# A change to a kernel

A Trainium2 kernel in Tile. Each change is traced through the code before it is run; then its result is given, and at the end why.

## The inputs

From the reference program:

~~~python
D_MODEL = 1024
BATCH = 1
SEQ = 128
DEPTH = 2
DEC_BATCH = 1
DEC_SEQ = 512
PAST_LEN = 128
GRID_W = 64
HEAD_DIM = 64
N_EVEN = (DEPTH + 1) // 2
N_ODD = DEPTH // 2
H_A = 8
Q_RANK = 256
KV_RANK = 128
NOPE_A = 64
ROPE_A = 32
V_A = 64
QK_A = NOPE_A + ROPE_A
H_B = 8
NA_ROWS = 8
NA_COLS = 16
H_C = 8
KV_C = 2
H_D = 8
KV_D = 2
SWA_HALF = 128
QBLOCK = 128
ROPE_THETA = 10000.0
EPS = 1e-6
NEG_INF = -1e30
EVEN_SPLITS = (Q_RANK, KV_RANK, ROPE_A, H_A * V_A, H_B * HEAD_DIM, H_B * HEAD_DIM, H_B * HEAD_DIM, H_B * HEAD_DIM)
EVEN_IN = sum(EVEN_SPLITS)
EVEN_MIX = H_A * V_A + H_B * HEAD_DIM
ODD_SPLITS = (H_C * HEAD_DIM, KV_C * HEAD_DIM, KV_C * HEAD_DIM, H_C * HEAD_DIM, H_D * HEAD_DIM, KV_D * HEAD_DIM, KV_D * HEAD_DIM, H_D * HEAD_DIM)
ODD_IN = sum(ODD_SPLITS)
ODD_MIX = H_C * HEAD_DIM + H_D * HEAD_DIM
kernel_name = 'hybrid_diffusion_prefix_trunk_step'
~~~

The reference program's inputs, by name, type and shape:

~~~text
x_prompt: float32 [1, 128, 1024]
x_sample: float32 [1, 512, 1024]
cache_mla_ckv: float32 [1, 1, 128, 128]
cache_mla_krope: float32 [1, 1, 128, 32]
cache_na_k: float32 [1, 1, 8, 128, 64]
cache_na_v: float32 [1, 1, 8, 128, 64]
cache_gqa_k: float32 [1, 1, 2, 128, 64]
cache_gqa_v: float32 [1, 1, 2, 128, 64]
cache_swa_k: float32 [1, 1, 2, 128, 64]
cache_swa_v: float32 [1, 1, 2, 128, 64]
c: float32 [1, 1024]
c_ctx: float32 [1024]
norm_g: float32 [2, 1024]
w_mod: float32 [2, 1024, 3072]
b_mod: float32 [2, 3072]
w_in_even: float32 [1, 1024, 2976]
mla_qa_g: float32 [1, 256]
w_q_up: float32 [1, 256, 768]
mla_kva_g: float32 [1, 128]
w_kv_up: float32 [1, 128, 1024]
mla_q_g: float32 [1, 96]
mla_k_g: float32 [1, 96]
na_q_g: float32 [1, 64]
na_k_g: float32 [1, 64]
na_rpb: float32 [1, 8, 15, 31]
w_out_even: float32 [1, 1024, 1024]
w_in_odd: float32 [1, 1024, 2560]
gqa_q_g: float32 [1, 64]
gqa_k_g: float32 [1, 64]
swa_q_g: float32 [1, 64]
swa_k_g: float32 [1, 64]
swa_sink: float32 [1, 8]
w_out_odd: float32 [1, 1024, 1024]
~~~

## The kernel

This version passes the check below. Parts that the changes do not touch are left out, as marked.

~~~python
from contextlib import ExitStack
import numpy as np
import concourse.bass as bass
import concourse.tile as tile
from concourse import mybir
from concourse._compat import with_exitstack
F32 = mybir.dt.float32
F32R = mybir.dt.float32r
AF = mybir.ActivationFunctionType
OP = mybir.AluOpType
AX = mybir.AxisListType
PSUM = bass.MemoryType.PSUM
DRAM = bass.MemoryType.DRAM
# ... lines 14 to 19 stand in the diff
R_QA, R_KVA, R_NAK, R_MQ, R_MK = 0, 256, 384, 512, 576
R_GQ, R_GK, R_SQ, R_SK, R_SINK, N_ROWS = 640, 768, 896, 1024, 1152, 1160
@with_exitstack
def trunk_kernel(ctx: ExitStack, tc: tile.TileContext, a: dict):
    nc = tc.nc
    V, S, G, T = nc.vector, nc.scalar, nc.gpsimd, nc.tensor
    dma = nc.sync.dma_start
    def pool(name, side="left", bufs=1, space=None):
        kw = dict(name=name, bufs=bufs, reuse_waits="tile")
        if space is not None:
            kw["space"] = space
        else:
            kw["side"] = side
        return tc.alloc_tile_pool(**kw)
    psum = pool("psum", space=PSUM)
    def ps_s():
        return psum.tile([128, 2, 512], F32, tag="S", name="ps_s", bufs=2)
    def ps_t():
        return psum.tile([128, 512], F32, tag="T", name="ps_t", bufs=4)
    def ps_o():
# ... lines 40 to 45 stand in the diff
    wp = pool("wp")
    ident = const.tile([128, 128], F32, name="ident")
    cols = const.tile([128, N_COLS], F32, name="cols")
    cT = const.tile([128, 8, 2], F32, name="cT")
    sel = const.tile([128, 2], F32, name="sel")
    sc = const.tile([128, 8, 32], F32, name="sc")
    bs1 = const.tile([128, 16], F32, name="bs1")
    modS = const.tile([128, 2, 8, 2], F32, name="modS")
    modB = const.tile([128, 2, 8, 2], F32, name="modB")
    modG = const.tile([128, 2, 8, 2], F32, name="modG")
    gcol = const.tile([128, 4], F32, name="gcol")
    S.preload_act_table_set("natural_log_exp_and_others")
    dma(out=cT, in_=a["cT"])
    dma(out=cols, in_=a["cols"])
    dma(out=ident, in_=a["ident"])
    dma(out=sel, in_=a["sel"])
    V.memset(sc, 0.0)
    ce = const.tile([128, 8, 2], F32, name="ce")
    S.activation(out=ce, in_=cT, func=AF.Exp, scale=-1.0)
    V.tensor_scalar(out=ce, in0=ce, scalar1=1.0, scalar2=None, op0=OP.add)
    V.reciprocal(out=ce, in_=ce)
    V.tensor_tensor(out=sc[:, :, 0:2], in0=cT, in1=ce, op=OP.mult)
    for l in range(2):
        V.tensor_scalar(out=bs1[:, 8 * l:8 * l + 8], in0=cols[:, C_B + 24 * l + 8:C_B + 24 * l + 16],
                        scalar1=1.0, scalar2=None, op0=OP.add)
    V.tensor_scalar(out=gcol[:, 0:1], in0=cols[:, C_NAQ:C_NAQ + 1], scalar1=-(64 ** -0.5), scalar2=None, op0=OP.mult)
    V.tensor_scalar(out=gcol[:, 1:2], in0=cols[:, C_NAK:C_NAK + 1], scalar1=1.0, scalar2=None, op0=OP.mult)
    V.tensor_scalar(out=gcol[:, 2:3], in0=cols[:, C_MQ:C_MQ + 1], scalar1=-(96 ** -0.5), scalar2=None, op0=OP.mult)
    V.tensor_scalar(out=gcol[:, 3:4], in0=cols[:, C_MK:C_MK + 1], scalar1=1.0, scalar2=None, op0=OP.mult)
# ... lines 75 to 77 left out
        S.activation(out=y, in_=x, func=AF.Ln)
        S.activation(out=y, in_=y, func=AF.Exp, scale=-0.5)
        V.scalar_tensor_tensor(out=t, in0=y, scalar=-0.5, in1=y, op0=OP.mult, op1=OP.mult)
        V.tensor_tensor(out=t, in0=t, in1=x, op=OP.mult)
        V.scalar_tensor_tensor(out=y, in0=t, scalar=1.5, in1=y, op0=OP.add, op1=OP.mult)
        return y
    def rstd(p, ss, n, d, nm):
        r = p.tile([128, n], F32, tag="rs" + nm, name="rs", bufs=2)
        V.tensor_scalar(out=r, in0=ss, scalar1=1.0 / d, scalar2=EPS, op0=OP.mult, op1=OP.add)
        return rsqrt(p, r, n, nm)
    def seg(src, off, n, nseg=1, stride=0):
        X = src.shape[1]
        def f(k):
            return bass.AP(tensor=src.tensor, offset=src.offset + k * 128 * X + off,
                           ap=[[X, 128], [stride, nseg], [1, n]])
# ... lines 93 to 95 left out
    for p in range(4):
        chunks["BP%d" % p] = (seg(we, 928 + 128 * p, 128, 4, 512), 4, 128)
    chunks["GA"] = (seg(we, 416, 512), 1, 512)
    chunks["E0"] = (seg(we, 0, 416), 1, 416)
    chunks["C1"] = (seg(wo, 0, 256, 2, 512), 2, 256)
    chunks["GC"] = (seg(wo, 768, 512), 1, 512)
    chunks["C2"] = (seg(wo, 256, 256, 2, 1536), 2, 256)
    chunks["D1"] = (seg(wo, 1280, 512), 1, 512)
    chunks["GD"] = (seg(wo, 2048, 512), 1, 512)
# ... lines 105 to 112 stand in the diff
        i = st["load"]
        if i >= len(pieces):
            return
        st["load"] += 1
        c, k = pieces[i]
        f, ns, n = chunks[c]
        t = wp.tile([128, 512], F32, tag="raw", name="raw", bufs=NRAW)
        dma(out=t[:, 0:ns * n].rearrange("p (s n) -> p s n", s=ns), in_=f(k))
        raws[i] = t
    def split_w(dst_hi, dst_lo, src, i):
        S.activation(out=dst_hi, in_=src, func=AF.Copy)
        (V if i % 2 else G).tensor_tensor(out=dst_lo, in0=src, in1=f32(dst_hi), op=OP.subtract)
    wextra = []
    def wtile():
# ... lines 127 to 132 left out
        return wp.tile([128, 2, 512], F32R, tag="W", name="W", bufs=NW)
    def conv():
        i = st["conv"]
        if i >= len(pieces):
            return
        st["conv"] += 1
        c, k = pieces[i]
        _, ns, n = chunks[c]
        w = ns * n
        t = wtile()
        r = raws.pop(i)
        split_w(t[:, 0, 0:w], t[:, 1, 0:w], r[:, 0:w], i)
        W[c, k] = t
        load_raw()
    PASS = ((0, 0), (0, 1), (1, 0))
    def wmod_load(p, l, c0s, n, bufs):
        t = p.tile([128, 8, len(c0s) * n], F32, tag="wm", name="wm", bufs=bufs)
        src = a["w_mod"]
        for i, c0 in enumerate(c0s):
# ... lines 152 to 160 left out
        S.activation(out=out, in_=ps[:, 0:n], func=AF.Copy)
# ... lines 162 to 164 left out
        V.tensor_scalar(out=modS[:, l, j, :], in0=ps[:, 0:2], scalar1=bs1[:, 8 * l + j:8 * l + j + 1],
                        scalar2=cols[:, C_G + 8 * l + j:C_G + 8 * l + j + 1], op0=OP.add, op1=OP.mult)
        V.tensor_scalar(out=modB[:, l, j, :], in0=ps[:, 2:4], scalar1=cols[:, C_B + 24 * l + j:C_B + 24 * l + j + 1],
                        scalar2=None, op0=OP.add)
# ... lines 169 to 184 left out
    def xrow(x, t, perm):
        if t == 4:
            return a["x_prompt"]
        src = a["x_sample"]
        if perm:
            return bass.AP(tensor=src.tensor, offset=src.offset + 16 * t * D, ap=[[D, 16], [64 * D, 8], [1, D]])
        return src[128 * t:128 * t + 128, :]
    def norm_rows(p, x):
        j = p.tile([128, 1024], F32, tag="junk", name="junk", bufs=1)
        ss = p.tile([128, 1], F32, tag="nss", name="nss", bufs=2)
        S.activation(out=j, in_=x, func=AF.Square, accum_out=ss)
        r = rstd(p, ss, 1, D, "n")
        V.tensor_scalar(out=x, in0=x, scalar1=r, scalar2=None, op0=OP.mult)
    def h_evac(hT, l, j, n0, n, ps, p, v):
        sc_, sh_ = modS[:, l, j, v:v + 1], modB[:, l, j, v:v + 1]
        hi, lo = hT[:, j, 0, n0:n0 + n], hT[:, j, 1, n0:n0 + n]
        S.activation(out=hi, in_=ps, func=AF.Identity, scale=sc_, bias=sh_)
        t = p.tile([128, 512], F32, tag="h32", name="h32", bufs=2)
        V.tensor_scalar(out=t[:, 0:n], in0=ps, scalar1=sc_, scalar2=sh_, op0=OP.mult, op1=OP.add)
        G.tensor_tensor(out=lo, in0=t[:, 0:n], in1=f32(hi), op=OP.subtract)
    def tok_units(hT, t, c, c0, c1, getps, post, last):
        box = {}
        def unit(k0):
            def f():
                if k0 == 0:
                    box["ps"] = getps()
                ps = box["ps"]
                for k in (k0, k0 + 1):
                    for i, (x, y) in enumerate(PASS):
                        T.matmul(ps[:, 0:c1 - c0], lhsT=hT[:, k, x, 128 * t:128 * t + 128],
                                 rhs=W[c, k][:, y, c0:c1], start=(k == 0 and i == 0), stop=(k == 7 and i == 2))
                if last:
                    conv()
                    conv()
                if k0 == 6:
# ... lines 220 to 226 stand in the diff
                if hf == 0 and k0 == 0:
                    box["g"] = dst()
                if k0 == 0:
                    box["ps"] = ps_c()
                ps, g = box["ps"], box["g"]
                for k in (k0, k0 + 1):
                    for i, (x, y) in enumerate(PASS):
                        T.matmul(ps[:, 0:320], lhsT=W[c, k][:, x, c0:c0 + 128],
                                 rhs=hT[:, k, y, 320 * hf:320 * hf + 320],
                                 start=(k == 0 and i == 0), stop=(k == 7 and i == 2))
                if last and hf == 1:
                    conv()
# ... lines 239 to 245 stand in the diff
                    V.tensor_tensor(out=gs, in0=ps[:, 0:320], in1=e, op=OP.mult)
            return f
        return [(6 * 320 / 2.4, unit(hf, k)) for hf in range(2) for k in (0, 2, 4, 6)]
    filler = []
    credit = [0.0]
    def fill(ns):
        credit[0] += ns
        while filler and credit[0] > 0:
            c, f = filler.pop(0)
            f()
            credit[0] -= c
    def drain():
        fill(1e9)
        credit[0] = 0.0
    def emit(units):
        for _, f in units:
            f()
    evn = [0]
    def copy_ps(out, in_):
        evn[0] += 1
        if evn[0] % 2:
            V.tensor_copy(out, in_)
        else:
            S.activation(out=out, in_=in_, func=AF.Copy)
    def softmax_fin(P, den, n, w):
        V.reciprocal(out=den, in_=den)
        G.tensor_tensor(out=P, in0=P, in1=den[:, :, None].to_broadcast([128, n, w]), op=OP.mult)
# ... lines 273 to 279 left out
    def band_pair(p, Q, KH, KL, Vt, nb, sink, y, g, perm, budget, mid=None):
# ... lines 281 to 283 left out
        def scores(j):
# ... lines 285 to 296 left out
            P = p.tile([128, 2, 512], F32, tag="P", name="P", bufs=3)
            m = p.tile([128, 2], F32, tag="m", name="m", bufs=4)
            den = p.tile([128, 2], F32, tag="den", name="den", bufs=4)
            if j < 4:
                n0 = BANDS[j][3]
                for e in range(2):
                    V.tensor_tensor_reduce(out=P[:, e, 0:w], in0=s[:, e, 0:w], in1=nb[e][:, n0:n0 + w], scale=1.0,
                                           scalar=3e38 if sink is None else sink[e][1], op0=OP.add, op1=OP.min,
                                           accum_out=m[:, e:e + 1])
                src = P
            else:
# ... lines 308 to 311 left out
                src = s
            for e in range(2):
                S.activation(out=P[:, e, 0:w], in_=src[:, e, 0:w], func=AF.Exp, scale=-1.0, bias=m[:, e:e + 1],
                             accum_out=den[:, e:e + 1])
# ... lines 316 to 343 left out
        def out():
            o = ps_o()
            parts = (("c", 0, 2, 0), ("c", 11, 2, 256), (0, 1, 2, 0), (1, 2, 3, 0), (2, 6, 3, 128), (3, 10, 2, 256))
# ... lines 347 to 373 left out
    class Full:
        def __init__(self, p, npair, prep, score, Vt, y, gates, perm, budget, glist=None, g0=0):
# ... lines 376 to 381 left out
        def s_step(self, h, t):
# ... lines 383 to 385 left out
            P = p.tile([128, 640], F32, tag="P", name="P", bufs=4)
# ... lines 387 to 389 left out
            S.activation(out=P.rearrange("p (u n) -> p u n", u=2), in_=s[:, :, 0:320], func=AF.Exp, scale=-1.0, bias=m,
                         accum_out=den)
# ... lines 392 to 394 left out
        def p_step(self, i):
# ... lines 396 to 399 left out
            P = p.tile([128, 2, 128], F32, tag="Pp", name="Pp", bufs=1)
# ... lines 401 to 403 left out
            for e in range(2):
                S.activation(out=P[:, e, :], in_=s[:, e, 0:128], func=AF.Exp, scale=-1.0, bias=m[:, e:e + 1],
                             accum_out=den[:, e:e + 1])
            softmax_fin(P, den, 2, 128)
            self.Pp[i] = P
        def t_step(self, h, t):
# ... lines 410 to 413 left out
            P = self.P[h, t]
# ... lines 415 to 423 left out
        def pt_step(self, i):
            p = self.p
            P = self.Pp.pop(i)
# ... lines 427 to 443 left out
        def run(self):
            steps = []
            for i in range(self.npair):
                steps += [(2 * i, t) for t in range(4)] + [("p", i)] + [(2 * i + 1, t) for t in range(4)]
            LAG = 2
            self.prep(0)
            self.prep(1)
            for n in range(len(steps) + LAG):
                if n < len(steps):
                    x = steps[n]
                    if x[0] == "p":
                        self.p_step(x[1])
                    else:
                        self.s_step(*x)
                        if x[1] == 0 and 0 < x[0] < 2 * self.npair - 1:
                            self.prep(x[0] + 1)
                fill(self.budget)
                if n >= LAG:
                    x = steps[n - LAG]
                    if x[0] == "p":
                        self.pt_step(x[1])
                    else:
                        self.t_step(*x)
                        if x[0] % 2 and x[1] == 3:
                            fill(self.budget)
                            self.out(x[0] // 2)
    def hi_lo(p, hi, lo, src, gain=None):
# ... lines 471 to 476 left out
    def acopy(out, in_, gain=None):
        if gain is None:
            S.activation(out=out, in_=in_, func=AF.Copy)
        else:
            S.activation(out=out, in_=in_, func=AF.Copy, scale=gain)
    def lo_of(out, src, hi, gain=None):
# ... lines 483 to 492 left out
    def k_dup(K, e, dst, src, gain=None):
        a0, a1 = 64 * e, 64 * e + 64
        gn = None if gain is None else gain[a0:a1]
        for h0 in (0, 64):
            acopy(dst(K[h0:h0 + 64]), src[a0:a1], gn)
    def transposes(ps, srcs):
        for i, s in enumerate(srcs):
            w = s.shape[1]
            T.transpose(ps[0:w, 128 * i:128 * i + 128], s, ident)
    y0 = pool("y0", side="right")
    hp = pool("hT0", side="right")
    hT = hp.tile([128, 8, 2, 640], F32R, name="hT")
    yAt = y0.tile([128, 4, 640], F32, name="yAt")
# ... lines 506 to 512 stand in the diff
        gB.append(bp.tile([128, 640], F32, tag="gB", name="gB", bufs=2))
        return gB[-1]
    def new_gA():
        gA.append(ga.tile([128, 640], F32, tag="gA", name="gA", bufs=4))
        return gA[-1]
    sp = pool("start")
# ... lines 519 to 525 left out
        dma(out=x, in_=xrow(None, t, True))
# ... lines 527 to 549 left out
    def start_proj(j):
        for i, (x, y) in enumerate(PASS):
            for t in range(5):
                T.matmul(accs[t][:, 0:384], lhsT=hT[:, j, x, 128 * t:128 * t + 128], rhs=W["BP0", j][:, y, 0:384],
                         start=(j == 0 and i == 0), stop=(j == 7 and i == 2), skip_group_check=True)
    for j in range(8):
        ms = start_mod(j)
        start_h(j, ms)
        conv()
        if j + 3 < 8:
            start_load(j + 3)
        if j > 0:
            start_proj(j - 1)
    start_proj(7)
# ... lines 564 to 569 stand in the diff
    maskB = bp.tile([128, 896], F32, name="maskB")
    nakrow = bp.tile([128, 128], F32, name="nakrow")
    rows = a["rows"]
    def brow(t, r0, n):
        dma(out=t, in_=bass.AP(tensor=rows.tensor, offset=rows.offset + r0, ap=[[0, 128], [1, n]]))
    dma(out=naK, in_=a["nakT"])
    dma(out=naV, in_=a["nav"])
    dma(out=maskB, in_=a["maskB"])
    brow(nakrow, R_NAK, 128)
# ... lines 579 to 582 left out
    def b_post(p):
        def f(t, ps):
            S.activation(out=vv[p][:, t, :], in_=ps[:, 256:384], func=AF.Copy)
            q = qk[p][:, t, :]
            V.tensor_copy(q, ps[:, 0:256])
            sq = bp.tile([128, 256], F32, tag="sq", name="sq", bufs=2)
            S.activation(out=sq, in_=q, func=AF.Square)
            ss = bp.tile([128, 4], F32, tag="ss", name="ss", bufs=2)
            V.tensor_reduce(out=ss, in_=sq.rearrange("p (h d) -> p h d", h=4), axis=AX.X, op=OP.add)
            r = rstd(bp, ss, 4, 64, "b")
            qv = q.rearrange("p (h d) -> p h d", h=4)
            G.tensor_tensor(out=qv, in0=qv, in1=r[:, :, None].to_broadcast([128, 4, 64]), op=OP.mult)
            if t == 4:
                kn = bp.tile([128, 128], F32, tag="kn", name="kn", bufs=1)
                G.tensor_tensor(out=kn, in0=q[:, 128:256], in1=nakrow, op=OP.mult)
                dma(out=a["new_na_k"][2 * p:2 * p + 2].rearrange("h t d -> t h d"),
                    in_=kn.rearrange("t (h d) -> t h d", h=2))
                dma(out=a["new_na_v"][2 * p:2 * p + 2].rearrange("h t d -> t h d"),
                    in_=vv[p][:, 4, :].rearrange("t (h d) -> t h d", h=2))
        return f
    def b_prep(p):
        gq, gk = gcol[:, 0:1], gcol[:, 1:2]
        Q, KH = [], []
        for e in range(2):
            Q.append(bp.tile([128, 640], F32R, tag="Q", name="Q", bufs=2))
            KH.append(bp.tile([128, 896], F32R, tag="KH", name="KH", bufs=2))
        KL = bp.tile([128, 896], F32R, tag="KL", name="KL", bufs=1)
# ... lines 610 to 629 left out
    def b_bias(p):
        nb = []
        for e in range(2):
            r = bp.tile([128, 384], F32, tag="rpb", name="rpb", bufs=2)
            dma(out=r, in_=a["rpbT"][2 * p + e])
            t = bp.tile([128, 1152], F32, tag="nb", name="nb", bufs=2)
            G.memset(t[:, 256:384], 0.0)
            G.memset(t[:, 768:896], 0.0)
            G.tensor_tensor(out=t[:, 0:256], in0=maskB[:, 0:256], in1=r[:, 0:256], op=OP.subtract)
            G.tensor_tensor(out=t[:, 384:768], in0=maskB[:, 256:640], in1=r, op=OP.subtract)
# ... lines 640 to 666 stand in the diff
    Av = at.tile([128, 6, 8, 64], F32, name="Av")
    ep = pool("ep")
    wq = ep.tile([128, 2, 2, 768], F32R, name="wq")
# ... lines 670 to 685 stand in the diff
    for i in range(5):
        r = wp.tile([128, 512], F32, tag="raw", name="upraw", bufs=NRAW)
        if i < 2:
            dma(out=r, in_=a["w_kv_up"][:, 512 * i:512 * i + 512])
            hi, lo = wkv[:, 0, 512 * i:512 * i + 512], wkv[:, 1, 512 * i:512 * i + 512]
            split_w(hi, lo, r, i)
        else:
            k, c0 = divmod(512 * (i - 2), 768)
            done = 0
            while done < 512:
                n = min(512 - done, 768 - c0)
                dma(out=r[:, done:done + n], in_=a["w_q_up"][128 * k:128 * k + 128, c0:c0 + n])
                split_w(wq[:, k, 0, c0:c0 + n], wq[:, k, 1, c0:c0 + n], r[:, done:done + n], i)
                done += n
                k, c0 = k + 1, 0
    hi_lo(ep, ck2[:, 0, :], ck2[:, 1, :], ckT)
    krs = ep.tile([128, 6], F32, name="krs")
    def e_rope_k(t):
        j = ep.tile([128, 32], F32, tag="kj", name="kj", bufs=2)
        S.activation(out=j, in_=kr[:, t, :], func=AF.Square, accum_out=krs[:, t:t + 1])
        V.tensor_scalar(out=krs[:, t:t + 1], in0=krs[:, t:t + 1], scalar1=96 * EPS, scalar2=None, op0=OP.add)
        rot = ep.tile([128, 32], F32, tag="rot", name="rot", bufs=2)
        tt = min(t, 4)
        V.tensor_tensor(out=rot, in0=kr[:, t, :], in1=tabs[:, 2, tt, :], op=OP.mult)
        if t < 4:
            m2 = ep.tile([128, 32], F32, tag="m2", name="m2", bufs=2)
            V.tensor_tensor(out=m2[:, 0:16], in0=kr[:, t, 16:32], in1=tabs[:, 3, tt, 0:16], op=OP.mult)
            V.tensor_tensor(out=m2[:, 16:32], in0=kr[:, t, 0:16], in1=tabs[:, 3, tt, 16:32], op=OP.mult)
            V.tensor_tensor(out=rot, in0=rot, in1=m2, op=OP.add)
        return rot
    def e_kv(t, lhs):
        ps = ps_s()
        for u in range(2):
            for i, (x, y) in enumerate(PASS):
                T.matmul(ps[:, u, :], lhsT=lhs(x), rhs=wkv[:, y, 512 * u:512 * u + 512], start=(i == 0), stop=(i == 2))
        rot = e_rope_k(t)
        pv = ps.rearrange("p u (h x) -> p (u h) x", x=128)
        S.activation(out=Av[:, t], in_=pv[:, :, 64:128], func=AF.Copy)
        sq = ep.tile([128, 8, 96], F32, tag="esq", name="esq", bufs=1)
        S.activation(out=sq[:, :, 0:64], in_=pv[:, :, 0:64], func=AF.Square)
        ss = ep.tile([128, 8], F32, tag="ess", name="ess", bufs=2)
        V.tensor_reduce(out=ss, in_=sq[:, :, 0:64], axis=AX.X, op=OP.add)
        V.tensor_scalar(out=ss, in0=ss, scalar1=krs[:, t:t + 1], scalar2=1.0 / 96, op0=OP.add, op1=OP.mult)
        r = rsqrt(ep, ss, 8, "k")
        rb = r[:, :, None]
        V.tensor_tensor(out=Ak[:, t, :, 0:64], in0=pv[:, :, 0:64], in1=rb.to_broadcast([128, 8, 64]), op=OP.mult)
        G.tensor_tensor(out=Ak[:, t, :, 64:96], in0=rot[:, None, :].to_broadcast([128, 8, 32]),
                        in1=rb.to_broadcast([128, 8, 32]), op=OP.mult)
    def e_q(t, LT):
        ps = ps_s()
# ... lines 736 to 742 left out
        sq = ep.tile([128, 8, 96], F32, tag="esq", name="esq", bufs=1)
        pq = ps[:, :, 0:384]
        S.activation(out=sq.rearrange("p (u h) d -> p u (h d)", u=2), in_=pq, func=AF.Square)
        ss = ep.tile([128, 8], F32, tag="ess", name="ess", bufs=2)
        V.tensor_reduce(out=ss, in_=sq, axis=AX.X, op=OP.add)
        r = rstd(ep, ss, 8, 96, "q")
        for u in range(2):
            V.tensor_tensor(out=Aq[:, t, 4 * u:4 * u + 4, :], in0=ps[:, u, 0:384].rearrange("p (h d) -> p h d", h=4),
                            in1=r[:, 4 * u:4 * u + 4, None].to_broadcast([128, 4, 96]), op=OP.mult)
        x = Aq[:, t, :, 64:96]
        cg = tabs[:, 0, t, None, :].to_broadcast([128, 8, 32])
        if t == 4:
            G.tensor_tensor(out=x, in0=x, in1=cg, op=OP.mult)
            return
        m1 = ep.tile([128, 8, 32], F32, tag="qm1", name="qm1", bufs=1)
        m2 = ep.tile([128, 8, 32], F32, tag="qm2", name="qm2", bufs=1)
        G.tensor_tensor(out=m1, in0=x, in1=cg, op=OP.mult)
        for i in range(2):
# ... lines 761 to 783 stand in the diff
        transposes(ps, [l[:, 128 * i:128 * i + 128] for i in range(3)])
        LT = ep.tile([128, 2, 384], F32R, tag="LT", name="LT", bufs=1)
# ... lines 786 to 805 stand in the diff
            box = {}
            def ld(i=i, box=box):
                if what == "gate":
                    box["wm"] = wmod_load(p, l, (2048 + 256 * i,), 256, 2)
                else:
                    box["wm"] = wmod_load(p, l, (1024 + 128 * i, 128 * i), 128, 2)
            def mv(i=i, box=box):
                ms = p.tile([128, 256], F32, tag="ms", name="ms", bufs=1)
                matvec(box["wm"], 256, ms, ps_c())
                (mod_G if what == "gate" else mod_T)(l, i, ms, ps_c())
# ... lines 816 to 821 left out
        def f(i=i, mv=mv):
            mv()
            if i + 2 < len(mods):
                mods[i + 2][0]()
# ... lines 826 to 828 left out
    def a_prep(h):
# ... lines 830 to 841 left out
    def a_score(h, t, s):
        t_ = AK[h]
        if t == 4:
            for i, (x, y) in enumerate(PASS):
                T.matmul(s, lhsT=t_[x][:, 1280:1408], rhs=t_[y][:, 640:768], start=(i == 0), stop=(i == 2))
            return
        for i, (x, y) in enumerate(PASS):
# ... lines 849 to 872 stand in the diff
        for t in range(5):
            if t < 4:
# ... lines 875 to 894 stand in the diff
    at.release()
    ga.release()
    hp = pool("hT1")
# ... lines 898 to 907 stand in the diff
        ss = op.tile([128, 1], F32, tag="nss", name="nss", bufs=2)
        S.activation(out=xn, in_=x, func=AF.Square, accum_out=ss)
        r = rstd(op, ss, 1, D, "n")
        V.tensor_scalar(out=xn, in0=x, scalar1=r, scalar2=None, op0=OP.mult)
        pend.append((t, xn))
    def l1_h():
        t, xn = pend.pop(0)
        v = int(t == 4)
        for q in range(2):
            ps = ps_t()
            for i in range(4):
                j = 4 * q + i
                T.transpose(ps[:, 128 * i:128 * i + 128], xn[:, 128 * j:128 * j + 128], ident)
            for i in range(4):
                h_evac(hT1, 1, 4 * q + i, 128 * t, 128, ps[:, 128 * i:128 * i + 128], op, v)
    pend = []
    def l1_done(t, x):
# ... lines 925 to 934 stand in the diff
    yCt = y1.tile([128, 4, 640], F32, name="yCt")
    ropeO = cp.tile([128, 2, 5, 64], F32, name="ropeO")
    orow = cp.tile([128, 520], F32, name="orow")
    nsink = cp.tile([128, 8], F32, name="nsink")
    qscale = cp.tile([128, 1], F32, name="qscale")
    ctxk = cp.tile([128, 2, 128], F32, name="ctxk")
    ctxv = cp.tile([128, 2, 128], F32, name="ctxv")
    kvC = cp.tile([128, 5, 256], F32, name="kvC")
    kvD = cp.tile([128, 5, 256], F32, name="kvD")
    dma(out=ropeO, in_=a["ropeO"])
    brow(orow, R_GQ, 520)
    dma(out=ctxk[:, 0, :], in_=a["gkT"])
    dma(out=ctxk[:, 1, :], in_=a["skT"])
    dma(out=ctxv[:, 0, :], in_=a["gv"])
    dma(out=ctxv[:, 1, :], in_=a["sv"])
    V.tensor_scalar(out=nsink, in0=orow[:, 512:520], scalar1=-1.0, scalar2=None, op0=OP.mult)
    V.memset(qscale, -(64 ** -0.5))
    gC, gD = [], []
    def new_g(lst):
        def f():
            lst.append(cp.tile([128, 640], F32, tag="g", name="g", bufs=4))
            return lst[-1]
        return f
    otabs = {}
    def tables(i):
        t = cp.tile([128, 2, 5, 64], F32, tag="tab%d" % (i % 2), name="tab", bufs=1)
        for u in range(2):
            r0 = 128 * i + 64 * u
# ... lines 963 to 988 stand in the diff
        return z.rearrange("p (h d) -> p h d", d=64)
    def kv_out(kv, kname, vname):
        for nm, c0 in ((kname, 0), (vname, 128)):
# ... lines 992 to 1016 stand in the diff
        pq, pp = ps_t(), ps_t()
        transposes(pq, [src[:, t, 128 * i:128 * i + 128] for t in range(4)])
        transposes(pp, [src[:, 4, 128 * i:128 * i + 128]])
        for e in range(2):
            q_stack(Q[e], e, pq, 0, 512, qscale)
            q_stack(Q[e], e, pp[:, 0:128], 512, 640, qscale)
        return Q
    def k_prep(kv, ctx_k, front):
        KH = [cp.tile([128, 896], F32R, tag="KH", name="KH", bufs=2) for _ in range(2)]
        KL = [cp.tile([128, 896], F32R, tag="KL", name="KL", bufs=2) for _ in range(2)]
# ... lines 1027 to 1029 left out
        for e in range(2):
            h0, h1 = 64 * e, 64 * e + 64
            for src, c0, n in ((pk, 128, 512), (pp[:, 0:128], 768, 128), (ctx_k, 640, 128), (ctx_k, 0, 128)):
                if c0 == 0 and not front:
                    continue
                k_dup(KH[e], e, lambda z: z[:, c0:c0 + n], src)
                for b in (0, 64):
                    lo_of(KL[e][b:b + 64, c0:c0 + n], src[h0:h1], KH[e][h0:h1, c0:c0 + n])
        return KH, KL
    tables(0)
# ... lines 1040 to 1047 stand in the diff
    for t in range(5):
        filler.extend(tok_units(hT1, t, "C2", 0, 512, ps_c, cpost(qc[1], kvD, 0, 3, ("new_swa_k", "new_swa_v")), t == 4))
    c2 = pool("c2", side="right")
    KHc, KLc = k_prep(kvC, ctxk[:, 0, :], False)
    fill(6000)
    Qc = {}
    def c_score(h, t, s):
        e, kvh = h % 2, h // 4
        q, hs = Qc[h], slice(64 * e, 64 * e + 64)
        qs = slice(128 * t, 128 * t + 128)
# ... lines 1058 to 1065 left out
    def Vc(kc, h):
        c0 = 64 * (h // 4)
# ... lines 1068 to 1070 left out
    def c_half(i, budget):
        def prep(h):
# ... lines 1073 to 1077 left out
    drain()
    tables(2)
    qd = [new_qt(), new_qt()]
    for t in range(5):
        filler.extend(tok_units(hT1, t, "D1", 0, 512, ps_c, dpost(qd), t == 4))
    for i in range(3):
        filler.extend(gate_units(hT1, "GD", 128 * i, new_g(gD), cp, False))
    c_half(1, 2300)
    drain()
    emit(gate_units(hT1, "GD", 384, new_g(gD), cp, True))
    c2.release()
    hp.release()
# ... lines 1090 to 1101 stand in the diff
        def Vt(kc, e, p=p):
            c0 = 64 * (p // 2)
            if kc == "c":
                return ctxv[:, 1, c0:c0 + 64]
            return kvD[:, 4 if kc == "p" else kc, 128 + c0:192 + c0]
        def mid(p=p):
            if p < 3:
# ... lines 1109 to 1122 stand in the diff
         ("new_swa_k", (2, 128, 64)), ("new_swa_v", (2, 128, 64))]
_SHAPES = [(1, 128, 1024), (1, 512, 1024), (1, 1, 128, 128), (1, 1, 128, 32), (1, 1, 8, 128, 64), (1, 1, 8, 128, 64),
           (1, 1, 2, 128, 64), (1, 1, 2, 128, 64), (1, 1, 2, 128, 64), (1, 1, 2, 128, 64)]
def _constants():
    out = {"ident": np.eye(128, dtype=np.float32)}
    sel = np.zeros((128, 2), np.float32)
# ... lines 1129 to 1152 left out
    for j, k0, n in ((3, 32, 256), (1, 0, 384), (0, 0, 256)):
        qc = 16 * j + q // 8
        kc = k0 + np.arange(n) // 8
        cs = np.clip(qc - 8, 0, 48)[:, None]
# ... lines 1157 to 1216 left out
~~~

## The check

Each version is built for the chip and then run in the instruction-level simulator with its race detector on. The run must end, and the outputs must be finite and agree with the reference within bounds. A version can fail by a data race, a semaphore race, a deadlock, NaN or inf, wrong values, a read of memory that it has not written, or a refusal by the build. The simulator fills memory that was never written with NaN and refuses most reads of bytes that still belong to an earlier tile. Tile gives a tile its slot at its first write; tiles of one tag take their slots in the order in which the code first writes them, while other ready work may be reordered; a deadlock over slots is found when the kernel is built. The race detector takes semaphore waits and drains, with what follows from them, as order. Queue order serves between TensorE's matmuls and transposes, except in the row-tile case below; on another engine it does not order a compute instruction's write after an earlier compute instruction's read, whatever the distance. It also counts as data races, when nothing orders them, two engines on one PSUM bank and 32-partition quadrant, reads included; two matmuls from different row tiles of one tiling mode into one bank and quadrant; and two Pool instructions in which different Q7 cores both read or both write the same 16 partitions, the cores being counted from each operand's start partition. A wait on an engine's compute instruction covers its earlier compute instructions. Most reads of SBUF or PSUM bytes last written under another tensor's name are refused, padding included.

## Change 1, to the kernel above

~~~diff
--- before.py
+++ after.py
@@ -14,6 +14,8 @@
 D = 1024
 EPS = 1e-6
 BIG = 1e30
+BUDA = 1150
+BUDD = 950
 NW = 9
 NRAW = 4
 C_G, C_B, C_NAQ, C_NAK, C_MQ, C_MK, N_COLS = 0, 16, 64, 65, 66, 67, 68
@@ -40,6 +42,10 @@
         return psum.tile([128, 512], F32, tag="T", name="ps_o", bufs=4)
     def ps_c():
         return psum.tile([128, 512], F32, tag="T", name="ps_c", bufs=4)
+    alt = [0]
+    def ps_x():
+        alt[0] += 1
+        return ps_o() if alt[0] % 2 else ps_c()
     def f32(ap):
         return ap.bitcast(F32)
     const = pool("const")
@@ -105,8 +111,12 @@
     for l, w in ((0, a["w_out_even"]), (1, a["w_out_odd"])):
         for hf in range(2):
             chunks["WO%d%d" % (l, hf)] = (seg(w, 512 * hf, 512), 1, 512)
-    order = ["BP0", "BP1", "BP2", "BP3", "GA", "E0", "WO00", "WO01", "C1", "GC", "C2", "D1", "GD", "WO10", "WO11"]
-    pieces = [(c, k) for c in order for k in range(8)]
+    EARLY = (range(4, 8), range(4))
+    LATE = (range(4), range(4, 8))
+    def wo_pieces(l):
+        return [("WO%d%d" % (l, hf), k) for ks in (EARLY[l], LATE[l]) for hf in range(2) for k in ks]
+    pieces = [(c, k) for c in ("BP0", "BP1", "BP2", "BP3", "E0", "GA") for k in range(8)] + wo_pieces(0)
+    pieces += [(c, k) for c in ("C1", "GC", "C2", "D1", "GD") for k in range(8)] + wo_pieces(1)
     raws, W = {}, {}
     st = {"load": 0, "conv": 0}
     def load_raw():
@@ -220,7 +230,7 @@
                     post(t, ps)
             return f
         return [(6 * (c1 - c0) / 2.4, unit(k)) for k in (0, 2, 4, 6)]
-    def gate_units(hT, c, c0, dst, p, last):
+    def gate_units(hT, c, c0, dst, p, last, bufs=2):
         box = {}
         def unit(hf, k0):
             def f():
@@ -239,7 +249,7 @@
                     conv()
                 if k0 == 6:
                     gs = g[:, 320 * hf:320 * hf + 320]
-                    e = p.tile([128, 320], F32, tag="ge", name="ge", bufs=2)
+                    e = p.tile([128, 320], F32, tag="ge", name="ge", bufs=bufs)
                     S.activation(out=e, in_=ps[:, 0:320], func=AF.Exp, scale=-1.0)
                     S.activation(out=e, in_=e, func=AF.Ln, bias=1.0)
                     S.activation(out=e, in_=e, func=AF.Exp, scale=-1.0)
@@ -506,7 +516,6 @@
     yBt = y0.tile([128, 4, 640], F32, name="yBt")
     yA = [yAt[:, i, :] for i in range(4)]
     yB = [yBt[:, i, :] for i in range(4)]
-    ga = pool("ga")
     gA = []
     gB = []
     def new_gB():
@@ -564,6 +573,7 @@
     for _ in range(NW - 8):
         conv()
     sp.release()
+    e0p = pool("e0p", side="right")
     bp = pool("bp")
     naK = bp.tile([128, 4, 128], F32, name="naK")
     naV = bp.tile([128, 512], F32, name="naV")
@@ -640,27 +650,52 @@
             G.tensor_tensor(out=t[:, 896:1152], in0=maskB[:, 640:896], in1=r[:, 128:384], op=OP.subtract)
             nb.append(t)
         return nb
+    erow = e0p.tile([128, 384], F32, name="erow")
+    kr = e0p.tile([128, 6, 32], F32, name="kr")
+    brow(erow, R_QA, 384)
+    dma(out=kr[:, 5, :], in_=a["krope_c"])
+    lats = {}
+    def e0_post(t, ps):
+        j = bp.tile([128, 256], F32, tag="sq", name="sq", bufs=2)
+        ss = e0p.tile([128, 2], F32, tag="ess2", name="ess2", bufs=2)
+        S.activation(out=j, in_=ps[:, 0:256], func=AF.Square, scale=1.0 / 16, accum_out=ss[:, 0:1])
+        S.activation(out=j[:, 0:128], in_=ps[:, 256:384], func=AF.Square, scale=128 ** -0.5, accum_out=ss[:, 1:2])
+        S.activation(out=kr[:, t, :], in_=ps[:, 384:416], func=AF.Copy)
+        r = rstd(e0p, ss, 2, 1, "l")
+        l = e0p.tile([128, 384], F32, tag="lat", name="lat", bufs=5)
+        V.scalar_tensor_tensor(out=l[:, 0:256], in0=ps[:, 0:256], scalar=r[:, 0:1], in1=erow[:, 0:256],
+                               op0=OP.mult, op1=OP.mult)
+        V.scalar_tensor_tensor(out=l[:, 256:384], in0=ps[:, 256:384], scalar=r[:, 1:2], in1=erow[:, 256:384],
+                               op0=OP.mult, op1=OP.mult)
+        if t == 4:
+            dma(out=a["new_mla_ckv"], in_=l[:, 256:384])
+            dma(out=a["new_mla_krope"], in_=kr[:, 4, :])
+        lats[t] = l
     b_new(0)
     for t in range(5):
         b_post(0)(t, accs[t])
     for p in range(4):
+        if p == 0:
+            emit(gate_units(hT, "BP%d" % p, 384, new_gB, bp, True))
         nb = b_bias(p)
         prep = b_prep(p)
-        emit(gate_units(hT, "BP%d" % p, 384, new_gB, bp, True))
+        if p > 0:
+            emit(gate_units(hT, "BP%d" % p, 384, new_gB, bp, True))
         if p < 3:
             b_new(p + 1)
             for t in range(5):
                 filler.extend(tok_units(hT, t, "BP%d" % (p + 1), 0, 384, ps_c, b_post(p + 1), False))
         else:
-            for i in range(4):
-                filler.extend(gate_units(hT, "GA", 128 * i, new_gA, bp, i == 3))
+            for t in range(5):
+                filler.extend(tok_units(hT, t, "E0", 0, 416, ps_c, e0_post, t == 4))
         def Vt(kc, e, p=p):
             if kc == "c":
                 return naV[:, 128 * p + 64 * e:128 * p + 64 * e + 64]
             return vv[p][:, 4 if kc == "p" else kc, 64 * e:64 * e + 64]
-        band_pair(bp, *prep, Vt, nb, None, yB[p], gB[p], True, 3600 if p < 3 else 4300)
+        band_pair(bp, *prep, Vt, nb, None, yB[p], gB[p], True, 3600)
         drain()
     bp.release()
+    ga = pool("ga")
     at = pool("at")
     Aq = at.tile([128, 5, 8, 96], F32, name="Aq")
     Ak = at.tile([128, 6, 8, 96], F32, name="Ak")
@@ -670,16 +705,12 @@
     wkv = ep.tile([128, 2, 1024], F32R, name="wkv")
     ropeE = ep.tile([128, 2, 5, 32], F32, name="ropeE")
     tabs = ep.tile([128, 4, 5, 32], F32, name="tabs")
-    erow = ep.tile([128, 512], F32, name="erow")
     krow = ep.tile([128, 128], F32, name="krow")
-    kr = ep.tile([128, 6, 32], F32, name="kr")
     ckT = ep.tile([128, 128], F32, name="ckT")
     ck2 = ep.tile([128, 2, 128], F32R, name="ck2")
     dma(out=ropeE, in_=a["ropeE"])
-    brow(erow[:, 0:384], R_QA, 384)
     brow(krow, R_MQ, 128)
     dma(out=ckT, in_=a["ckvT"])
-    dma(out=kr[:, 5, :], in_=a["krope_c"])
     for i in range(4):
         base, r0 = ropeE[:, i % 2], (i // 2) * 64 + (i % 2) * 32
         G.tensor_tensor(out=tabs[:, i], in0=base, in1=krow[:, None, r0:r0 + 32].to_broadcast([128, 5, 32]), op=OP.mult)
@@ -761,23 +792,6 @@
             G.tensor_tensor(out=m2[:, :, 16 * i:16 * i + 16], in0=Aq[:, t, :, 80 - 16 * i:96 - 16 * i],
                             in1=tabs[:, 1, t, None, 16 * i:16 * i + 16].to_broadcast([128, 8, 16]), op=OP.mult)
         V.tensor_tensor(out=x, in0=m1, in1=m2, op=OP.add)
-    lats = {}
-    def e0_post(t, ps):
-        j = ep.tile([128, 256], F32, tag="ej", name="ej", bufs=1)
-        ss = ep.tile([128, 2], F32, tag="ess2", name="ess2", bufs=2)
-        S.activation(out=j, in_=ps[:, 0:256], func=AF.Square, scale=1.0 / 16, accum_out=ss[:, 0:1])
-        S.activation(out=j[:, 0:128], in_=ps[:, 256:384], func=AF.Square, scale=128 ** -0.5, accum_out=ss[:, 1:2])
-        S.activation(out=kr[:, t, :], in_=ps[:, 384:416], func=AF.Copy)
-        r = rstd(ep, ss, 2, 1, "l")
-        l = ep.tile([128, 384], F32, tag="lat", name="lat", bufs=3)
-        V.scalar_tensor_tensor(out=l[:, 0:256], in0=ps[:, 0:256], scalar=r[:, 0:1], in1=erow[:, 0:256],
-                               op0=OP.mult, op1=OP.mult)
-        V.scalar_tensor_tensor(out=l[:, 256:384], in0=ps[:, 256:384], scalar=r[:, 1:2], in1=erow[:, 256:384],
-                               op0=OP.mult, op1=OP.mult)
-        if t == 4:
-            dma(out=a["new_mla_ckv"], in_=l[:, 256:384])
-            dma(out=a["new_mla_krope"], in_=kr[:, 4, :])
-        lats[t] = l
     def e_up(t):
         l = lats.pop(t)
         ps = ps_t()
@@ -786,20 +800,51 @@
         hi_lo(ep, LT[:, 0, :], LT[:, 1, :], ps[:, 0:384])
         e_q(t, LT)
         e_kv(t, lambda x: LT[:, x, 256:384])
-    for t in range(7):
-        if t < 5:
-            emit(tok_units(hT, t, "E0", 0, 416, ps_c, e0_post, t == 4))
-        if t == 1:
-            e_kv(5, lambda x: ck2[:, x, :])
-        if t >= 2:
-            e_up(t - 2)
+    for i in range(4):
+        filler.extend(gate_units(hT, "GA", 128 * i, new_gA, ep, i == 3, 1))
+    e_kv(5, lambda x: ck2[:, x, :])
+    for t in range(5):
+        e_up(t)
+        fill(5200)
+    drain()
     ep.release()
+    e0p.release()
     hp.release()
-    wxa = pool("wxa", side="right")
     ap = pool("ap")
-    wextra.append((wxa, "Wa", 3))
-    for _ in range(3):
-        conv()
+    partd = pool("partd", space=DRAM)
+    parts = [partd.tile([640, 1024], F32, name="part%d" % l) for l in range(2)]
+    def split_y(p, yt, src, t, i):
+        S.activation(out=yt[:, :, 0, :], in_=src[:, :, 128 * t:128 * t + 128], func=AF.Copy)
+        (V if i % 2 else G).tensor_tensor(out=yt[:, :, 1, :], in0=src[:, :, 128 * t:128 * t + 128],
+                                          in1=f32(yt[:, :, 0, :]), op=OP.subtract)
+    def part_units(l, src, p):
+        out = []
+        for t in range(5):
+            for hf in range(2):
+                box = {}
+                def unit(u, t=t, hf=hf, box=box, ybox=[None]):
+                    def f():
+                        if u == 0:
+                            if hf == 0:
+                                yts[t] = p.tile([128, 4, 2, 128], F32R, tag="ytp", name="ytp", bufs=2)
+                                split_y(p, yts[t], src, t, t)
+                            box["ps"] = ps_c()
+                        ps = box["ps"]
+                        for i in (2 * u, 2 * u + 1):
+                            k = EARLY[l][i]
+                            for j, (x, y) in enumerate(PASS):
+                                T.matmul(ps, lhsT=yts[t][:, i, x, :], rhs=W["WO%d%d" % (l, hf), k][:, y, :],
+                                         start=(i == 0 and j == 0), stop=(i == 3 and j == 2))
+                            if t == 4:
+                                conv()
+                        if u == 1:
+                            c = p.tile([128, 512], F32, tag="part", name="part", bufs=2)
+                            copy_ps(c, ps)
+                            dma(out=parts[l][128 * t:128 * t + 128, 512 * hf:512 * hf + 512], in_=c)
+                    return f
+                out += [(1280, unit(0)), (1280, unit(1))]
+        return out
+    yts = {}
     def mod_units(p, l, what):
         out = []
         for i in range(4 if what == "gate" else 8):
@@ -849,24 +894,27 @@
             for u in range(2):
                 T.matmul(s[:, u, 0:320], lhsT=t_[x][:, 768 + 128 * t:896 + 128 * t], rhs=t_[y][:, 320 * u:320 * u + 320],
                          start=(i == 0), stop=(i == 2))
-    Full(ap, 4, a_prep, a_score, lambda kc, h: Av[:, kc, h, :], yA, gA, True, 450).run()
+    pu = part_units(0, yBt, ap)
+    mix = filler[:]
+    filler.clear()
+    while mix or pu:
+        filler.extend(mix[:1] + pu[:1])
+        del mix[:1], pu[:1]
+    Full(ap, 4, a_prep, a_score, lambda kc, h: Av[:, kc, h, :], yA, gA, True, BUDA).run()
     drain()
-    def out_proj(l, ys, p, xin, done):
+    def out_proj(l, src, p, xin, done):
         gbs = [gate_rows(l, p, v) for v in range(2)]
-        ysp = {}
-        xres = {}
+        ysp, xres, pres = {}, {}, {}
         def split(t):
-            yt = p.tile([128, 8, 2, 128], F32R, tag="yt", name="yt", bufs=2)
-            for j in range(2):
-                src = ys[j][:, :, 128 * t:128 * t + 128]
-                hi, lo = yt[:, 4 * j:4 * j + 4, 0, :], yt[:, 4 * j:4 * j + 4, 1, :]
-                S.activation(out=hi, in_=src, func=AF.Copy)
-                (V if j else G).tensor_tensor(out=lo, in0=src, in1=f32(hi), op=OP.subtract)
-            ysp[t] = yt
+            ysp[t] = p.tile([128, 4, 2, 128], F32R, tag="yt", name="yt", bufs=2)
+            split_y(p, ysp[t], src, t, t)
         def load(t):
             x = p.tile([128, 1024], F32, tag="xres", name="xres", bufs=3)
             dma(out=x, in_=xin(t))
             xres[t] = x
+            x = p.tile([128, 1024], F32, tag="pres", name="pres", bufs=3)
+            dma(out=x, in_=parts[l][128 * t:128 * t + 128, :])
+            pres[t] = x
         load(0)
         load(1)
         split(0)
@@ -875,20 +923,18 @@
                 split(t + 1)
             if t < 3:
                 load(t + 2)
-            n = 0
             for hf in range(2):
-                ps = ps_c()
-                c = "WO%d%d" % (l, hf)
-                for k in range(8):
-                    for i, (u, v) in enumerate(PASS):
-                        T.matmul(ps, lhsT=ysp[t][:, k, u, :], rhs=W[c, k][:, v, :],
-                                 start=(k == 0 and i == 0), stop=(k == 7 and i == 2))
-                    n += 1
-                    if t == 4 and n <= NW:
+                ps = ps_x()
+                for i, k in enumerate(LATE[l]):
+                    for j, (u, v) in enumerate(PASS):
+                        T.matmul(ps, lhsT=ysp[t][:, i, u, :], rhs=W["WO%d%d" % (l, hf), k][:, v, :],
+                                 start=(i == 0 and j == 0), stop=(i == 3 and j == 2))
+                    if t == 4:
                         conv()
+                cs = slice(512 * hf, 512 * hf + 512)
                 tmp = p.tile([128, 512], F32, tag="otmp", name="otmp", bufs=2)
-                cs = slice(512 * hf, 512 * hf + 512)
-                V.tensor_tensor(out=tmp, in0=ps, in1=gbs[int(t == 4)][:, cs], op=OP.mult)
+                V.tensor_tensor(out=tmp, in0=ps, in1=pres[t][:, cs], op=OP.add)
+                V.tensor_tensor(out=tmp, in0=tmp, in1=gbs[int(t == 4)][:, cs], op=OP.mult)
                 G.tensor_tensor(out=xres[t][:, cs], in0=xres[t][:, cs], in1=tmp, op=OP.add)
             done(t, xres[t])
     ap.release()
@@ -898,10 +944,11 @@
     hT1 = hp.tile([128, 8, 2, 640], F32R, name="hT1")
     x1d = pool("x1d", space=DRAM)
     x1 = x1d.tile([640, 1024], F32, name="x1")
-    op = pool("op")
-    wextra.append((op, "Wo", 4))
+    wxc = pool("wxc")
+    wextra.append((wxc, "Wc", 4))
     for _ in range(4):
         conv()
+    op = pool("op")
     def l1_norm(t, x):
         dma(out=x1[128 * t:128 * t + 128, :], in_=x)
         xn = op.tile([128, 1024], F32, tag="xn", name="xn", bufs=2)
@@ -925,10 +972,9 @@
         if pend:
             l1_h()
         l1_norm(t, x)
-    out_proj(0, (yAt, yBt), op, lambda t: xrow(None, t, False), l1_done)
+    out_proj(0, yAt, op, lambda t: xrow(None, t, False), l1_done)
     l1_h()
     op.release()
-    wxa.release()
     y0.release()
     y1 = pool("y1", side="right")
     cp = pool("cp", side="right")
@@ -963,26 +1009,34 @@
             G.tensor_tensor(out=t[:, u], in0=ropeO[:, u], in1=orow[:, None, r0:r0 + 64].to_broadcast([128, 5, 64]),
                             op=OP.mult)
         otabs[i] = t
-    def rope_o(x, n, t, tab):
+    def rope_o(m1, m2, x, n, t, tab):
         def tb(u, c0, c1):
             return tab[:, u, t, None, c0:c1].to_broadcast([128, n, c1 - c0])
-        if t == 4:
-            G.tensor_tensor(out=x, in0=x, in1=tb(0, 0, 64), op=OP.mult)
-            return
-        m1 = cp.tile([128, 4, 64], F32, tag="m1", name="m1", bufs=1)
-        m2 = cp.tile([128, 4, 64], F32, tag="m2", name="m2", bufs=1)
-        G.tensor_tensor(out=m1[:, 0:n], in0=x, in1=tb(0, 0, 64), op=OP.mult)
-        for i in range(2):
-            V.tensor_tensor(out=m2[:, 0:n, 32 * i:32 * i + 32], in0=x[:, :, 32 - 32 * i:64 - 32 * i],
-                            in1=tb(1, 32 * i, 32 * i + 32), op=OP.mult)
-        V.tensor_tensor(out=x, in0=m1[:, 0:n], in1=m2[:, 0:n], op=OP.add)
-    def norm_heads(x, n):
-        sq = cp.tile([128, 4, 64], F32, tag="m1", name="sq", bufs=1)
-        S.activation(out=sq[:, 0:n], in_=x, func=AF.Square)
-        ss = cp.tile([128, 4], F32, tag="ss", name="ss", bufs=2)
+        V.tensor_tensor(out=m1, in0=x, in1=tb(0, 0, 64), op=OP.mult)
+        if t < 4:
+            for i in range(2):
+                V.tensor_tensor(out=m2[:, :, 32 * i:32 * i + 32], in0=x[:, :, 32 - 32 * i:64 - 32 * i],
+                                in1=tb(1, 32 * i, 32 * i + 32), op=OP.mult)
+    def norm_rope(t, ps, parts):
+        n = sum(x[0] for x in parts)
+        sq = cp.tile([128, 6, 64], F32, tag="sq", name="sq", bufs=1)
+        m1 = cp.tile([128, 6, 64], F32, tag="m1", name="m1", bufs=1)
+        m2 = cp.tile([128, 6, 64], F32, tag="m2", name="m2", bufs=1)
+        S.activation(out=sq[:, 0:n], in_=heads(ps[:, 0:64 * n]), func=AF.Square)
+        h = 0
+        for k, tab, _ in parts:
+            rope_o(m1[:, h:h + k], m2[:, h:h + k], heads(ps[:, 64 * h:64 * (h + k)]), k, t, tab)
+            h += k
+        ss = cp.tile([128, 8], F32, tag="ss", name="ss", bufs=2)
         V.tensor_reduce(out=ss[:, 0:n], in_=sq[:, 0:n], axis=AX.X, op=OP.add)
         r = rstd(cp, ss[:, 0:n], n, 64, "o%d" % n)
-        V.tensor_tensor(out=x, in0=x, in1=r[:, :, None].to_broadcast([128, n, 64]), op=OP.mult)
+        if t < 4:
+            G.tensor_tensor(out=m1[:, 0:n], in0=m1[:, 0:n], in1=m2[:, 0:n], op=OP.add)
+        h = 0
+        for k, _, dst in parts:
+            (G if k == 4 else V).tensor_tensor(out=dst, in0=m1[:, h:h + k],
+                                               in1=r[:, h:h + k, None].to_broadcast([128, k, 64]), op=OP.mult)
+            h += k
     def new_qt():
         return cp.tile([128, 5, 256], F32, tag="qt", name="qt", bufs=3)
     def heads(z):
@@ -992,25 +1046,15 @@
             dma(out=a[nm].rearrange("h t d -> t h d"), in_=heads(kv[:, 4, c0:c0 + 128]))
     def cpost(qdst, kv, gq, gk, names):
         def f(t, ps):
-            S.activation(out=kv[:, t, :], in_=ps[:, 256:512], func=AF.Copy)
-            V.tensor_copy(qdst[:, t, :], ps[:, 0:256])
-            x = heads(qdst[:, t, :])
-            norm_heads(x, 4)
-            rope_o(x, 4, t, otabs[gq])
-            x = heads(kv[:, t, 0:128])
-            norm_heads(x, 2)
-            rope_o(x, 2, t, otabs[gk])
+            acopy(kv[:, t, 128:256], ps[:, 384:512])
+            norm_rope(t, ps, ((4, otabs[gq], heads(qdst[:, t, :])), (2, otabs[gk], heads(kv[:, t, 0:128]))))
             if t == 4:
                 kv_out(kv, *names)
         return f
     def dpost(dsts):
         def f(t, ps):
-            acopy(dsts[0][:, t, :], ps[:, 0:256])
-            V.tensor_copy(dsts[1][:, t, :], ps[:, 256:512])
-            for i in range(2):
-                x = heads(dsts[i][:, t, :])
-                norm_heads(x, 4)
-                rope_o(x, 4, t, otabs[2])
+            for i, d in enumerate(dsts):
+                norm_rope(t, ps[:, 256 * i:256 * i + 256], ((4, otabs[2], heads(d[:, t, :])),))
         return f
     def q_prep(src, i):
         Q = [cp.tile([128, 640], F32R, tag="Q", name="Q", bufs=4) for _ in range(2)]
@@ -1040,8 +1084,9 @@
     tables(1)
     qc = [new_qt(), new_qt()]
     for t in range(5):
-        emit(tok_units(hT1, t, "C1", 0, 512, ps_o if t % 2 else ps_c,
+        emit(tok_units(hT1, t, "C1", 0, 512, ps_x,
                        cpost(qc[0], kvC, 0, 1, ("new_gqa_k", "new_gqa_v")), t == 4))
+    wxc.release()
     for i in range(4):
         filler.extend(gate_units(hT1, "GC", 128 * i, new_g(gC), cp, i == 3))
     tables(3)
@@ -1090,12 +1135,13 @@
     wx2 = pool("wx2")
     y1d = pool("y1d")
     dp = pool("dp")
-    wextra.append((wx2, "Wd", 7))
+    wextra.append((wx2, "Wd", 3))
     yDt = y1d.tile([128, 4, 640], F32, name="yDt")
     maskD = dp.tile([128, 1152], F32, name="maskD")
     dma(out=maskD, in_=a["maskD"])
-    for _ in range(7):
+    for _ in range(3):
         conv()
+    filler.extend(part_units(1, yCt, dp))
     KHd, KLd = k_prep(kvD, ctxk[:, 1, :], True)
     nxt = [q_prep(qd[0], 0)]
     for p in range(4):
@@ -1109,14 +1155,15 @@
                 nxt.append(q_prep(qd[(p + 1) // 2], (p + 1) % 2))
         sink = [(orow[:, 512 + 2 * p + e:513 + 2 * p + e], nsink[:, 2 * p + e:2 * p + e + 1]) for e in range(2)]
         band_pair(dp, nxt[p], [KHd[p // 2]] * 2, [KLd[p // 2]] * 2, Vt, [maskD, maskD], sink, yDt[:, p, :], gD[p],
-                  False, 0, mid)
+                  False, BUDD, mid)
+    drain()
     dp.release()
     cp.release()
     op = pool("op2")
     def l1_out(t, x):
         dma(out=a["y_prompt"] if t == 4 else a["y_sample"][128 * t:128 * t + 128, :], in_=x)
-    out_proj(1, (yCt, yDt), op, lambda t: x1[128 * t:128 * t + 128, :], l1_out)
-    for p in (op, y1d, wx2, y1, x1d, wp, const, psum):
+    out_proj(1, yDt, op, lambda t: x1[128 * t:128 * t + 128, :], l1_out)
+    for p in (op, y1d, wx2, y1, x1d, partd, wp, const, psum):
         p.release()
 _OUTS = [("y_prompt", (128, 1024)), ("y_sample", (512, 1024)), ("new_mla_ckv", (128, 128)), ("new_mla_krope", (128, 32)),
          ("new_na_k", (8, 128, 64)), ("new_na_v", (8, 128, 64)), ("new_gqa_k", (2, 128, 64)), ("new_gqa_v", (2, 128, 64)),
~~~

### Trace

1. The hunks, in order.
- Constants BUDA and BUDD; `ps_x` alternates `ps_o` and `ps_c`, both PSUM tag "T", 4 slots.
- `pieces`: E0 moves before GA, and WO pieces split into early and late halves.
- `gate_units` gains `bufs` for tag "ge".
- `ga` opens after `bp.release()`; new right-side pool `e0p` holds erow, kr and lat (5 slots).
- `e0_post` moves into the B phase; E0 token units become the filler of p = 3.
- The GA gates become filler between the `e_up` calls.
- `wxa` goes; DRAM pool `partd` and `part_units` arrive; `out_proj` does half of k and adds `pres`.
- Wc (4) sits in its own pool `wxc`, and Wd drops from 7 to 3.
- `norm_rope` replaces `norm_heads` plus `rope_o`.
- The tail drains, and `partd` is released.

2. Pieces by index: BP0..BP3 are 0-31, E0 32-39, GA 40-47, WO0 early 48-55, WO0 late 56-63, C1 64-71, GC 72-79, C2 80-87, D1 88-95, GD 96-103, WO1 early 104-111, late 112-119. EARLY[0] is k 4-7, the yB rows; EARLY[1] is k 0-3, the yC rows. LATE matches yA and yD. `enumerate(LATE[l])` indexes the 4-chunk split tile with i and W with k, so the halves agree.

3. Conversions in the B phase. The start converts 8 plus `NW - 8` = 1, so 0-8 exist. A gate set with last=True converts two pieces in each of its four hf = 1 units: 17 after p = 0, then 25, 33, 41. Piece i takes the slot of i-9, and at p = 3 pieces 33-40 take 24-31, just read by the BP3 gate. E0 is then complete, and its t = 4 units convert 41-48 over 32-39. Nine W slots now hold 40-48, that is all of GA and WO00 k4. No extra pool is in `wextra` at this point. This phase closes.

4. The up-weight loads follow. `r = wp.tile([128, 512], F32, tag="raw", name="upraw", bufs=NRAW)` shares the four "raw" slots. Each `conv()` pops one raw and ends in `load_raw()`, so the number outstanding stays at the starting depth. The first `load_raw` calls are in lines left out. With the depth NRAW = 4 that the tag is sized for, pieces 49-52 fill the slots after conv 48. upraw 0-4 come later in the tag's order, so upraw 0 needs conv 49 to read its raw. wkv waits on convs 49 and 50, and wq (upraw 2-4) on convs 51 and 52.

5. When can conv 49 run? It writes W in the slot of piece 40, GA k0. Its code place is `gate_units(hT, "GA", 128 * i, new_gA, ep, i == 3, 1)` at i = 3, hf = 1. Piece 40's last reader is that unit's own matmul, filler unit 28 of 32 (counting from 0), into the `ps_c()` taken there. So the question is whether that PSUM tile can be had before wq exists.

6. The fills by hand: a unit costs 6*320/2.4 = 800. `fill(5200)` runs 7 units (credit -400), then 6 (0), 7, 6, and the last fill gets the remaining 6. Units done before `e_up(1)`, (2), (3), (4) are 7, 13, 20, 26. Units starting a PSUM tile are 0, 4, 8, ..., 28. The "T" order, with E for an `e_up`'s `ps_t`, is E0, g0, g4, E1, g8, g12, E2, g16, E3, g20, g24, E4, g28. A rounding step of one unit leaves g28 behind E4.

7. What frees E1? `hi_lo(ep, LT[:, 0, :], LT[:, 1, :], ps[:, 0:384])` into LT, `tag="LT", bufs=1`. E0's transpose and LT(0) need only lat and ident, so they proceed. LT(1) needs LT(0) released, thus `e_q(0, LT)` and `e_kv(0, ...)` finished, thus wq and wkv. Without them E1 keeps its bank. E2, E3 and E4 transpose from lat tiles already present (five lat slots) and keep theirs, since LT(2)-LT(4) wait behind LT(1). The gates in between free theirs after evacuation. E1-E4 are then all four "T" slots, and g28 must be first written after them.

8. The cycle: g28 waits for a "T" slot; that waits for E1's `hi_lo`; that for LT(0)'s readers; those for wq; that for upraw 2-4 in "raw"; those for convs 51 and 52, whose W slots (42 and 43) free only after unit 29, which accumulates in g28. Conv 49 waits on unit 28 likewise. Reordering other ready work cannot break it, because each link is a slot in tag order or a data dependence.

9. Did the removed loop avoid this? There E0's t = 4 units held the converting calls, placed after `e_up(0)` and `e_up(1)` only. E1 held one of four banks, token unit 4 got another, and convs 49-52 ran. Three lat slots sufficed since the transposes release them. So the four-raw depth fits the passing code, and the change is what puts the converting units behind four blocked `e_up` tiles. A shallower starting depth would leave a free raw slot through which the five upraws could rotate; the hidden call decides that.

10. The remaining conversions. GA's i = 3 gives 57, part units of t = 4 give 65, Wc takes 65-68, `out_proj` 69-76. At C1 t = 4, convs 77-80 take 64, 69, 70, 71, and 81-84 wait for GC slots, on which GC itself does not depend. GC, C2, D1 and GD lag by four in the same manner. At GD's end 113-116 wait for 104-107, read by `part_units(1, ...)`; 117-119 go to Wd. No further cycle.

11. Other new accesses. `parts` is written in halves by DMA and read by `load(t)`; Tile tracks the DRAM tile, and t = 4 is drained before `out_proj`. In `norm_rope`, at t = 4 m2 is neither written nor read, because both sides carry `t < 4`. Pool operands m1, m2, r and dst are all SBUF; PSUM is read only by V and S, and each V op has one PSUM input. `kr[:, 5, :]` is loaded before `e_kv(5)`. Pool releases: e0p before hp on the right; ep, ap, at, ga nest on the left; wxc follows op.

12. Weighing: only steps 4 to 8 produce a fault. It holds on every schedule once four raws are outstanding, and would be found at build as a slot deadlock. The uncertainty is the unseen prefetch depth. The forecast is a deadlock between the "raw", "W", "LT" and "T" slots.

Verdict before the run: it deadlocks (chance of passing: 24 in 100).

### Result

The version deadlocked.

~~~text
DeadlockException: Deadlock detected!
Tile W_3488 (needed by I-3489, InstActivation from kernel.py::133) is waiting for a slot of tag 'W' (without tag= or offset=, a tile's tag is its name) of pool 'wp' (bufs=9); all of that tag's slots are held by W_2436, W_2723, W_2728, W_2739, W_2744, W_2767, W_2772, W_2783, W_2788.
Tile upraw_2863 (needed by I-2864, InstDMACopy from kernel.py::720) is waiting for a slot of tag 'raw' of pool 'wp' (bufs=4); all of that tag's slots are held by raw_2770, raw_2775, raw_2786, raw_2791.
Tile rot_3089 (needed by I-3090, InstTensorTensor from kernel.py::740) is waiting for a slot of tag 'rot' (without tag= or offset=, a tile's tag is its name) of pool 'ep' (bufs=2); all of that tag's slots are held by rot_2899, rot_2967.
Tile LT_3042 (needed by I-3043, InstActivation from kernel.py::482) is waiting for a slot of tag 'LT' (without tag= or offset=, a tile's tag is its name) of pool 'ep' (bufs=1); all of that tag's slots are held by LT_2920.
Tile m2_3338 (needed by I-3339, InstTensorTensor from kernel.py::743) is waiting for a slot of tag 'm2' (without tag= or offset=, a tile's tag is its name) of pool 'ep' (bufs=2); all of that tag's slots are held by m2_3091, m2_3212.
Tile ps_c_3481 (needed by I-3482, InstMatmult from kernel.py::244) is waiting for a slot of tag 'T' of pool 'psum' (bufs=4); all of that tag's slots are held by ps_t_3038, ps_t_3159, ps_t_3285, ps_t_3401.
If the tiles on a line above must be live at the same time, raise bufs= for their tag or give some of them another tag.
  line 1260, in kernel: with _tile.TileContext(nc, schedule_with_timeline_sim=True) as tc:
~~~

## Trying a fix

Step 8 holds. upraw_2863 faces raw_2770, raw_2775, raw_2786 and raw_2791; LT_3042 faces LT_2920; ps_c_3481 faces four ps_t tiles; W_3488 finds nine W slots held. Up-weights need staging outside "raw"; ep's "esq" slot is large enough and otherwise first used later.

~~~diff
--- before.py
+++ after.py
@@ -716,5 +716,5 @@
         G.tensor_tensor(out=tabs[:, i], in0=base, in1=krow[:, None, r0:r0 + 32].to_broadcast([128, 5, 32]), op=OP.mult)
     for i in range(5):
-        r = wp.tile([128, 512], F32, tag="raw", name="upraw", bufs=NRAW)
+        r = ep.tile([128, 512], F32, tag="esq", name="upraw", bufs=1)
         if i < 2:
             dma(out=r, in_=a["w_kv_up"][:, 512 * i:512 * i + 512])
~~~

The five up-weight loads now rotate through one "esq" slot and depend on no conversion, so wkv and wq complete, LT_2920 frees, and the four PSUM tiles drain before the last GA gate. A tile of 512 floats fits the 768-float slot, so no SBUF is added. The later W and raw counts show no cycle. The remaining risk is a fault in the later phases, such as race, space or value errors, that the deadlock hid. Chance of passing: 77 in 100.

The patched version passed the check.

The run shows that taking the `upraw` tiles out of "raw" is enough, not that they "need" it: a cut at another link was not tried. The patched version was not run on a chip. The patch cures the deadlock and keeps every hunk. Each `upraw` tile now waits for the previous one's splits. The five tiles take six DMA loads, not "five up-weight loads", and the four `ps_t` need not drain "before the last GA gate": the tile of `e_up(4)` is first written inside that gate's units, and unit 28 needs only one of the four slots. The later counts rested partly on left-out `wtile` lines.

## Why change 1 failed

The build stops on a cycle of slots. The deciding rule is the check's: tiles of one tag are first written in code order, so a tile whose turn has come holds back the later ones, and a deadlock over slots is found at build. In the earlier kernel the converting E0 units at t = 4 came after only `e_up(0)` and `e_up(1)`, so a "T" slot was left to them.

On a chip. The build stops while the instructions are being ordered, so no program exists and nothing reaches a chip.

The trace in hindsight. Steps 4 to 8 decided it. Step 4 asks too much in one place, and step 8 repeats it: `wkv` and `wq` do not need convs 49 to 52 one by one, since a single freed "raw" slot would serve all five `upraw` tiles in turn, as step 9 itself says. The cycle stands, because conv 49, the first to free such a slot, waits on unit 28 too.

Step 4 took the prefetch depth of four from the tag's size, the first `load_raw` calls being left out, and said so; the four raw holders settle it. Steps 9 and 12 leave it as the open doubt, now closed. Step 10's later W rotation also rests on part of `wtile`, which is left out, without saying so; the patched version, with the same rotation, shows no deadlock there. The `rot` and `m2` waits in the message were not traced; they are likely followers of the same unfilled `wkv`, which blocks `e_kv(5)` as well as the `e_up` calls.

To carry over. When a change moves the work that frees a prefetch tag's slots behind calls that need later tiles of that tag, list the holders of every shared tag (raw, W, LT, PSUM) in code order and look for a cycle.
